# Reordering of the layer-norm, weight-load, attention and feed-forward pipelines, and a new statistics path for the final layer norm

A Trainium2 kernel in raw Bass, reviewed for correctness before it was run.

## The reference

~~~python
import math
import jax, jax.numpy as jnp
from jax import lax
import numpy as np
D_MODEL = 1024
BATCH = 1
SEQ = 1024
DEPTH = 1
CHUNK = 64
Q_BLOCK = 128
A_HEADS = 8
A_HEAD_DIM = 64
B_Q_HEADS = 16
B_KV_HEADS = 2
B_GROUP = B_Q_HEADS // B_KV_HEADS
B_HEAD_DIM = 64
WINDOW = 128
WINDOW_CHUNKS = WINDOW // CHUNK
NUM_BUCKETS = 32
MAX_DISTANCE = 128
TOTAL_HEADS = A_HEADS + B_Q_HEADS
D_FF = 4 * D_MODEL
DEEPNORM_ALPHA = (2 * DEPTH) ** 0.25
DEEPNORM_BETA = (8 * DEPTH) ** -0.25
LN_EPS = 1e-5
NEG_INF = -1e30
A_QK_WIDTH = A_HEADS * 2 * A_HEAD_DIM
A_V_WIDTH = A_HEADS * 2 * A_HEAD_DIM
B_Q_WIDTH = B_Q_HEADS * B_HEAD_DIM
B_KV_WIDTH = B_KV_HEADS * B_HEAD_DIM
IN_WIDTH = 2 * A_QK_WIDTH + A_V_WIDTH + B_Q_WIDTH + 2 * B_KV_WIDTH + 2 * D_MODEL
kernel_name = 'hybrid_diffattn_swa_sink_gated_deepnorm'
def _split_points():
    sizes = (A_QK_WIDTH, A_QK_WIDTH, A_V_WIDTH, B_Q_WIDTH, B_KV_WIDTH, B_KV_WIDTH, D_MODEL, D_MODEL)
    pts, acc = [], 0
    for s in sizes[:-1]:
        acc += s
        pts.append(acc)
    return pts
def layer_norm(x, g, b):
    xf = x.astype(jnp.float32)
    mu = jnp.mean(xf, axis=-1, keepdims=True)
    var = jnp.mean(jnp.square(xf - mu), axis=-1, keepdims=True)
    y = (xf - mu) * lax.rsqrt(var + LN_EPS) * g.astype(jnp.float32) + b.astype(jnp.float32)
    return y.astype(x.dtype)
def t5_bucket(rel):
    half = NUM_BUCKETS // 2
    max_exact = half // 2
    sign = jnp.where(rel > 0, half, 0)
    n = jnp.abs(rel)
    nf = jnp.maximum(n, 1).astype(jnp.float32)
    large = max_exact + (jnp.log(nf / max_exact) / math.log(MAX_DISTANCE / max_exact) * (half - max_exact)).astype(jnp.int32)
    large = jnp.minimum(large, half - 1)
    return sign + jnp.where(n < max_exact, n, large)
def diff_attention(q, k, v, bias_table, lam, subln_g, lambda_init):
    bsz, s_len = q.shape[0], q.shape[1]
    nblk = s_len // Q_BLOCK
    scale = A_HEAD_DIM ** -0.5
    kpos = jnp.arange(s_len)
    kchunk = kpos // CHUNK
    vf = v.astype(jnp.float32)
    tbl = bias_table.astype(jnp.float32)
    def block(i):
        qb = lax.dynamic_slice_in_dim(q, i * Q_BLOCK, Q_BLOCK, axis=1)
        qpos = i * Q_BLOCK + jnp.arange(Q_BLOCK)
        bias = jnp.transpose(tbl[t5_bucket(kpos[None, :] - qpos[:, None])], (2, 0, 1))
        mask = kchunk[None, :] <= (qpos // CHUNK)[:, None]
        s = jnp.einsum('bqhmd,bkhmd->bhmqk', qb, k).astype(jnp.float32) * scale + bias[None, :, None]
        s = jnp.where(mask, s, NEG_INF)
        p = jax.nn.softmax(s, axis=-1)
        attn = p[:, :, 0] - lam * p[:, :, 1]
        return jnp.einsum('bhqk,bkhe->bqhe', attn, vf)
    o = lax.map(block, jnp.arange(nblk))
    o = jnp.moveaxis(o, 0, 1).reshape(bsz, s_len, A_HEADS, 2 * A_HEAD_DIM)
    o = o * lax.rsqrt(jnp.mean(jnp.square(o), axis=-1, keepdims=True) + LN_EPS) * subln_g.astype(jnp.float32)
    o = o * (1.0 - lambda_init)
    return o.reshape(bsz, s_len, A_HEADS * 2 * A_HEAD_DIM).astype(q.dtype)
def window_attention(q, k, v, bias_table, sinks):
    bsz, s_len = q.shape[0], q.shape[1]
    nblk = s_len // Q_BLOCK
    scale = B_HEAD_DIM ** -0.5
    def band(t):
        tp = jnp.pad(t, ((0, 0), (Q_BLOCK, 0), (0, 0), (0, 0)))
        tb = tp.reshape(bsz, nblk + 1, Q_BLOCK, B_KV_HEADS, B_HEAD_DIM)
        return jnp.concatenate([tb[:, :-1], tb[:, 1:]], axis=2)
    kb, vb = band(k), band(v)
    qb = q.reshape(bsz, nblk, Q_BLOCK, B_KV_HEADS, B_GROUP, B_HEAD_DIM)
    qi = jnp.arange(Q_BLOCK)
    kj = jnp.arange(2 * Q_BLOCK) - Q_BLOCK
    bias = bias_table.astype(jnp.float32)[t5_bucket(kj[None, :] - qi[:, None])]
    bias = bias.reshape(Q_BLOCK, 2 * Q_BLOCK, B_KV_HEADS, B_GROUP).transpose(2, 3, 0, 1)
    qc = qi // CHUNK
    kc = jnp.floor_divide(kj, CHUNK)
    local = (kc[None, :] <= qc[:, None]) & (qc[:, None] - kc[None, :] < WINDOW_CHUNKS)
    valid = (jnp.arange(nblk)[:, None] * Q_BLOCK + kj[None, :]) >= 0
    mask = local[None] & valid[:, None, :]
    s = jnp.einsum('bnqgrd,bnkgd->bngrqk', qb, kb).astype(jnp.float32) * scale + bias
    s = jnp.where(mask[None, :, None, None], s, NEG_INF)
    sink = sinks.astype(jnp.float32).reshape(B_KV_HEADS, B_GROUP)[None, None, :, :, None, None]
    m = jnp.maximum(jnp.max(s, axis=-1, keepdims=True), sink)
    e = jnp.exp(s - m)
    p = e / (jnp.sum(e, axis=-1, keepdims=True) + jnp.exp(sink - m))
    o = jnp.einsum('bngrqk,bnkgd->bnqgrd', p, vb.astype(jnp.float32))
    return o.reshape(bsz, s_len, B_Q_WIDTH).astype(q.dtype)
def setup_inputs(seed: int = 0) -> dict:
    key = jax.random.key(seed)
    ks = jax.random.split(key, 24)
    nrm = jax.random.normal
    f_in = D_MODEL ** -0.5
    col_scale = jnp.concatenate([
        jnp.ones((2 * A_QK_WIDTH,)), jnp.full((A_V_WIDTH,), DEEPNORM_BETA),
        jnp.ones((B_Q_WIDTH + B_KV_WIDTH,)), jnp.full((B_KV_WIDTH,), DEEPNORM_BETA),
        jnp.ones((2 * D_MODEL,))]) * f_in
    return {
        'x': nrm(ks[0], (BATCH, SEQ, D_MODEL)),
        'ln_in_g': 1.0 + 0.02 * nrm(ks[1], (D_MODEL,)),
        'ln_in_b': 0.02 * nrm(ks[2], (D_MODEL,)),
        'rel_bias': 0.5 * nrm(ks[3], (NUM_BUCKETS, TOTAL_HEADS)),
        'w_in': nrm(ks[4], (DEPTH, D_MODEL, IN_WIDTH)) * col_scale,
        'lambda_q1': 0.1 * nrm(ks[5], (DEPTH, A_HEAD_DIM)),
        'lambda_k1': 0.1 * nrm(ks[6], (DEPTH, A_HEAD_DIM)),
        'lambda_q2': 0.1 * nrm(ks[7], (DEPTH, A_HEAD_DIM)),
        'lambda_k2': 0.1 * nrm(ks[8], (DEPTH, A_HEAD_DIM)),
        'subln_g': 1.0 + 0.02 * nrm(ks[9], (DEPTH, 2 * A_HEAD_DIM)),
        'sinks': 0.5 * nrm(ks[10], (DEPTH, B_Q_HEADS)),
        'w_branch_a': nrm(ks[11], (DEPTH, A_V_WIDTH, D_MODEL)) * (DEEPNORM_BETA * A_V_WIDTH ** -0.5),
        'w_branch_b': nrm(ks[12], (DEPTH, B_Q_WIDTH, D_MODEL)) * (DEEPNORM_BETA * B_Q_WIDTH ** -0.5),
        'w_out': nrm(ks[13], (DEPTH, D_MODEL, D_MODEL)) * (DEEPNORM_BETA * f_in),
        'ln1_g': 1.0 + 0.02 * nrm(ks[14], (DEPTH, D_MODEL)),
        'ln1_b': 0.02 * nrm(ks[15], (DEPTH, D_MODEL)),
        'w_ff1': nrm(ks[16], (DEPTH, D_MODEL, D_FF)) * (DEEPNORM_BETA * f_in),
        'w_ff2': nrm(ks[17], (DEPTH, D_FF, D_MODEL)) * (DEEPNORM_BETA * D_FF ** -0.5),
        'ln2_g': 1.0 + 0.02 * nrm(ks[18], (DEPTH, D_MODEL)),
        'ln2_b': 0.02 * nrm(ks[19], (DEPTH, D_MODEL)),
    }
def reference(x, ln_in_g, ln_in_b, rel_bias, w_in, lambda_q1, lambda_k1, lambda_q2, lambda_k2, subln_g, sinks, w_branch_a, w_branch_b, w_out, ln1_g, ln1_b, w_ff1, w_ff2, ln2_g, ln2_b):
    bsz, s_len, _ = x.shape
    pts = _split_points()
    h = layer_norm(x, ln_in_g, ln_in_b)
    for l in range(DEPTH):
        lambda_init = 0.8 - 0.6 * math.exp(-0.3 * l)
        proj = h @ w_in[l]
        qa, ka, va, qb, kb, vb, ga, gb = jnp.split(proj, pts, axis=-1)
        lam = (jnp.exp(jnp.sum(lambda_q1[l].astype(jnp.float32) * lambda_k1[l].astype(jnp.float32)))
               - jnp.exp(jnp.sum(lambda_q2[l].astype(jnp.float32) * lambda_k2[l].astype(jnp.float32)))
               + lambda_init)
        ya = diff_attention(
            qa.reshape(bsz, s_len, A_HEADS, 2, A_HEAD_DIM),
            ka.reshape(bsz, s_len, A_HEADS, 2, A_HEAD_DIM),
            va.reshape(bsz, s_len, A_HEADS, 2 * A_HEAD_DIM),
            rel_bias[:, :A_HEADS], lam, subln_g[l], lambda_init)
        yb = window_attention(
            qb.reshape(bsz, s_len, B_KV_HEADS, B_GROUP, B_HEAD_DIM),
            kb.reshape(bsz, s_len, B_KV_HEADS, B_HEAD_DIM),
            vb.reshape(bsz, s_len, B_KV_HEADS, B_HEAD_DIM),
            rel_bias[:, A_HEADS:], sinks[l])
        merged = jax.nn.sigmoid(ga) * (ya @ w_branch_a[l]) + jax.nn.sigmoid(gb) * (yb @ w_branch_b[l])
        h = layer_norm(DEEPNORM_ALPHA * h + merged @ w_out[l], ln1_g[l], ln1_b[l])
        u = jnp.square(jax.nn.relu(h @ w_ff1[l]))
        h = layer_norm(DEEPNORM_ALPHA * h + u @ w_ff2[l], ln2_g[l], ln2_b[l])
    return h
_drawn_inputs = setup_inputs
def setup_inputs(seed=0):
    import zlib
    import numpy as np
    out = dict(_drawn_inputs(seed))
    spreads = {}
    factors = {'lambda_q1': 200.0,
     'lambda_k1': 5.041,
     'lambda_q2': 7.362,
     'lambda_k2': 8.0,
     'subln_g': 26.971,
     'sinks': 200.0,
     'w_branch_b': 14.882,
     'ln1_g': 7.881,
     'ln1_b': 7.885,
     'ln2_g': 24.738,
     'ln2_b': 24.024}
    for name, (base, spread) in spreads.items():
        noise = np.random.default_rng([zlib.crc32(name.encode()), seed]).standard_normal(out[name].shape)
        drawn = base * np.exp(spread * noise) if base else spread * noise
        out[name] = __import__('jax').numpy.asarray(drawn.astype(out[name].dtype))
    for name, factor in factors.items():
        out[name] = (out[name] * factor).astype(out[name].dtype)
    return out
~~~

## The kernel before

This version passed the check below.

Parts that the change does not touch are left out, as marked.

~~~python
import math
from contextlib import ExitStack
import numpy as np
import concourse.bass as bass
from concourse import mybir
F32 = mybir.dt.float32
F32R = mybir.dt.float32r
ALU = mybir.AluOpType
ACT = mybir.ActivationFunctionType
P = 128
SEQ = 1024
DM = 1024
KT = DM // P
NT = SEQ // P
HALF = 512
CHUNK = 64
HD = 64
A_HEADS = 8
B_HEADS = 16
B_PAIRS = B_HEADS // 2
BUCKETS = 32
D_FF = 4 * DM
FF_STEPS = D_FF // (2 * P)
ALPHA = 2.0 ** 0.25
EPS = 1e-5
MASKED = -1e30
LAMBDA_INIT = 0.2
SCALE = HD ** -0.5
LINE = 384
NEAR = 255
Q_A, K_A, V_A, Q_B, K_B, V_B, G_A, G_B = 0, 1024, 2048, 3072, 4096, 4224, 4352, 5376
TILES = ([(k, h) for h in range(A_HEADS) for k in ("qa", "ka", "va")]
# ... lines 33 to 35 left out
TILE = {t: n for n, t in enumerate(TILES)}
FREED_BY_ACT = ("va", "vb", "ga", "gb")
# ... lines 38 to 41 left out
BATCHES = []
# ... lines 43 to 45 left out
    for _i in range(NT):
        if _i == 0:
            if _h > 0:
                BATCHES += [("pa", _h - 1, NT - 1, b) for b in range(2)]
            BATCHES += [("va", _h, b) for b in range(2)]
        else:
            BATCHES += [("pa", _h, _i - 1, b) for b in range(1 + (_i - 1) // 4)]
BATCHES += [("pa", A_HEADS - 1, NT - 1, b) for b in range(2)]
BATCHES += [("vb", 0, b) for b in range(2)]
BATCHES += [("pb", j, s, b) for j in range(B_PAIRS) for s in range(NT // 2) for b in range(2)]
BATCHES += [(kind, t, b) for kind in ("yb", "ya", "h1") for t in range(NT) for b in range(2)]
BATCH = {b: n for n, b in enumerate(BATCHES)}
SCORES = [("a", h, i, m, c) for h in range(A_HEADS) for i in range(NT) for c in range(1 + i // 4) for m in range(2)]
SCORES += [("b", j, s, m, 0) for j in range(B_PAIRS) for s in range(NT // 2) for m in range(2)]
SCORE = {s: n for n, s in enumerate(SCORES)}
HALVES = [1, 1, 1, 1, 2, 2, 2, 2]
def program(nc, x, ln_in_g, ln_in_b, rel_bias, w_in, lambda_q1, lambda_k1, lambda_q2, lambda_k2, subln_g, sinks,
            w_branch_a, w_branch_b, w_out, ln1_g, ln1_b, w_ff1, w_ff2, ln2_g, ln2_b, bucket_onehot, identity, out):
    h_spill = nc.dram_tensor("h_spill", (SEQ, DM), F32, kind="Internal").ap()
    o_spill = nc.dram_tensor("o_spill", (SEQ, DM), F32, kind="Internal").ap()
    mix_spill = nc.dram_tensor("mix_spill", (KT, P, SEQ), F32, kind="Internal").ap()
    bias_line = nc.dram_tensor("bias_line", (A_HEADS + B_HEADS, LINE), F32, kind="Internal").ap()
    bias_rows = nc.dram_tensor("bias_rows", (A_HEADS + B_HEADS, P, LINE), F32, kind="Internal").ap()
    with ExitStack() as ctx:
        def sb(name, shape, dt=F32):
            return ctx.enter_context(nc.sbuf_tensor(name, shape, dt))
        def sem(name):
            return ctx.enter_context(nc.semaphore(name))
        y_at = -(-nc.sbuf_base // 32) * 32
        y = [sb("y_hi", [P, KT, SEQ], F32R), sb("y_lo", [P, KT, SEQ], F32R)]
        aux = [nc.alloc_sbuf_tensor_at(f"aux{i}", [P, 2, SEQ], F32, offset=y_at + (i * KT + 6) * SEQ * 4) for i in range(2)]
# ... lines 77 to 126 left out
        banks = [ctx.enter_context(nc.psum_tensor(f"bank{i}", [P, HALF], F32)) for i in range(8)]
        GEMM, SC, TR, PV = banks[0:2], banks[2:5], banks[5:7], banks[7]
        RING = [banks[2], banks[3], banks[4], banks[7]]
# ... lines 130 to 183 left out
        w2_loaded = sem("w2_loaded")
        w2_hi = sem("w2_hi")
        w2_lo = sem("w2_lo")
        u_full_done = sem("u_full_done")
        u_hi = sem("u_hi")
        u_lo = sem("u_lo")
        lam_act = sem("lam_act")
        lam_dve = sem("lam_dve")
        eps_ready = sem("eps_ready")
        dve_chain = sem("dve_chain")
        act_chain = sem("act_chain")
        pool_chain = sem("pool_chain")
        stored = sem("stored")
        y_norm = sem("y_norm")
        sq_done = sem("sq_done")
        block = ctx.enter_context(nc.Block())
        def w_source(kind, n):
            cols = {"qa": Q_A, "ka": K_A, "va": V_A, "kb": K_B, "vb": V_B, "ga": G_A, "gb": G_B}
            if kind == "qb":
                src = w_in[0].rearrange("(t p) c -> p t c", p=P)
                return [(w_raw[:, :, g * HD:(g + 1) * HD],
                         src[:, :, Q_B + (n + 8 * g) * HD:Q_B + (n + 8 * g + 1) * HD]) for g in range(2)]
            if kind == "mb":
                return [(w_raw[g * HD:(g + 1) * HD, :, :],
                         w_branch_b[0, g * HALF:(g + 1) * HALF, n * P:(n + 1) * P].rearrange("(t p) c -> p t c", p=HD))
                        for g in range(2)]
            if kind in cols:
                src = w_in[0, :, cols[kind] + n * P:cols[kind] + (n + 1) * P]
            elif kind == "ma":
                src = w_branch_a[0, :, n * P:(n + 1) * P]
            else:
# ... lines 215 to 255 left out
        def _(sp):
            def load_weights(n):
                if n >= 1:
                    sp.wait_ge(w_lo_done, n)
                for dst, src in w_source(*TILES[n]):
                    sp.dma_start(dst, src).then_inc(raw_loaded, 16)
            def constants(signal, *pairs):
                for dst, src in pairs:
                    sp.dma_start(dst, src).then_inc(signal, 16)
            for t in range(NT):
                sp.dma_start(res[:, t, :], x[0, t * P:(t + 1) * P, :]).then_inc(x_loaded[t], 16)
                if t == 0:
                    sp.dma_start(ln_in[0], row(ln_in_g)).then_inc(ln_in_loaded, 16)
                    sp.dma_start(ln_in[1], row(ln_in_b)).then_inc(ln_in_loaded, 16)
                if t == 1:
                    constants(table_loaded, (ident[:, :], identity), (onehot, bucket_onehot), (table, rel_bias))
                if t == 2:
                    load_weights(0)
            constants(const_loaded, (sink, row(sinks)), (sub_g, subln_g.rearrange("o e -> e o")),
                      *[(lam_rows[:, n, :], row(a)) for n, a in enumerate((lambda_q1, lambda_k1, lambda_q2, lambda_k2))])
            load_weights(1)
            sp.wait_ge(line_sb_done, 1)
            sp.dma_start(bias_line, line_sb).then_inc(line_dram, 16)
            sp.wait_ge(line_dram, 16)
            for g in range(3):
                sp.dma_start(bias_rows[8 * g:8 * g + 8],
                             bass.AP(bias_line.tensor, 8 * g * LINE, [[LINE, 8], [0, P], [1, LINE]])).then_inc(rows_dram[g], 16)
            def skewed(head, first, n):
                return bass.AP(bias_rows.tensor, head * P * LINE + NEAR + first, [[LINE - 1, P], [1, n]])
            def load_bias_a(h):
                if h >= 2:
                    sp.wait_ge(scores_read, SCORE[("a", h - 1, 0, 0, 0)])
# ... lines 288 to 295 left out
            for t in range(NT):
                sp.wait_ge(ln_done, t + 1)
                sp.dma_start(h_spill[t * P:(t + 1) * P, :], res[:, t, :]).then_inc(spilled, 16)
            for n in range(2, len(TILES)):
                kind, i = TILES[n]
# ... lines 301 to 311 left out
                if n >= 3 and TILES[n - 3][0] == "mb":
                    c = TILES[n - 3][1]
                    sp.wait_ge(freed_dve, freed(False, 2 * (n - 3) + 1))
                    sp.dma_start(mix_spill[c], mix[:, c % 4, :]).then_inc(mix_stored[c % 4], 16)
                    if c == 0:
                        for slot in range(4):
                            sp.wait_ge(o_stored[slot], 16 * A_HEADS * NT // 4)
                    sp.dma_start(res[:, c, :], o_spill[c * P:(c + 1) * P, :]).then_inc(o_loaded[c], 16)
                if kind == "ga" and i >= 4:
                    sp.wait_ge(mix_stored[i - 4], 32)
                    sp.dma_start(mix[:, i - 4, :], mix_spill[i - 4]).then_inc(mix_loaded[i - 4], 16)
                if n >= 3 and TILES[n - 3][0] == "ma" and TILES[n - 3][1] < 4:
                    c = TILES[n - 3][1]
                    sp.wait_ge(mixed, 2 * (c + 1))
                    sp.dma_start(mix[:, c, :], mix_spill[c + 4]).then_inc(mix_loaded[c], 16)
                if kind == "ma" and i == KT - 1:
                    load_weights(n + 1)
                    for t in range(NT):
                        sp.wait_ge(merged_lo, 2 * (t + 1))
                        sp.dma_start(res[:, t, :], h_spill[t * P:(t + 1) * P, :]).then_inc(res_loaded[t], 16)
                        if t < 4:
                            sp.wait_ge(mixed, 2 * (t + 5))
                        else:
                            sp.wait_ge(wo_lo[t % 2], (t - 4) // 2 + 1)
                        sp.dma_start(mix[:, t % 4, :], w_out[0, t * P:(t + 1) * P, :]).then_inc(wo_loaded[t], 16)
                    for part in wo_lo:
                        sp.wait_ge(part, KT // 2)
# ... lines 339 to 345 left out
                if kind == "ff" and i == 2:
                    sp.wait_ge(ln_done, 2 * NT)
                    sp.dma_start(ln_late[0], row(ln2_g)).then_inc(late_loaded, 16)
                    sp.dma_start(ln_late[1], row(ln2_b)).then_inc(late_loaded, 16)
            for t in range(NT):
                sp.wait_ge(ln_done, 2 * NT + t + 1)
                sp.dma_start(out[0, t * P:(t + 1) * P, :], res[:, t, :]).then_inc(stored, 16)
            sp.wait_ge(stored, 16 * NT)
            sp.wait_ge(spilled, 16 * NT)
# ... lines 355 to 358 left out
        def _(pe):
# ... lines 360 to 397 left out
            for t in range(NT):
                pe.wait_ge(ln_done, t + 1)
                for b in range(2):
                    transposes(("h0", t, b))
# ... lines 402 to 410 left out
                group(n, 1)
            def attend_a(h, i):
                n = h * NT + i
                pe.wait_ge(tr_lo, BATCH[("pa", h, i, i // 4)] + 1)
                if n:
                    pe.wait_ge(pv_read, n)
                for t in range(i + 1):
                    pe.matmul(PV[:, 0:2 * P], pT[0][:, t, :], v_a[:, t, :, :], start=t == 0, stop=False)
                    mm = pe.matmul(PV[:, 0:P], pT[1][:, t, :], v_a[:, t, 0, :], start=False, stop=t == i)
                mm.then_inc(pv_done, 1)
            for h in range(A_HEADS):
                at = 0
                for i in range(NT):
                    if i == 0:
                        pe.wait_ge(freed_dve, freed(False, 2 * TILE[("ka", h)] + 1))
                    for c in range(1 + i // 4):
                        scores("a", h, i, c, [(slice(i * P, (i + 1) * P), slice(c * HALF, min((c + 1) * HALF, (i + 1) * P)), 0)])
                    prev = (h, i - 1) if i else (h - 1, NT - 1)
                    if prev[0] >= 0:
                        pe.wait_ge(probs_ready, prev[0] * NT + prev[1] + 1)
                        for b in range(1 + prev[1] // 4):
                            transposes(("pa",) + prev + (b,))
                    for _ in range(HALVES[i]):
                        n = 3 * (h + 1) + at // 4
                        group(n, at // 2 % 2, range(at % 2 * 4, at % 2 * 4 + 4))
                        at += 1
                    if prev[0] >= 0:
                        attend_a(*prev)
                    if i == 0:
                        pe.wait_ge(freed_act, freed(True, 2 * TILE[("va", h)] + 1))
                        for b in range(2):
                            transposes(("va", h, b))
            pe.wait_ge(probs_ready, A_HEADS * NT)
            for b in range(2):
                transposes(("pa", A_HEADS - 1, NT - 1, b))
            attend_a(A_HEADS - 1, NT - 1)
            pe.wait_ge(freed_act, freed(True, 2 * TILE[("vb", 0)] + 1))
            for b in range(2):
# ... lines 449 to 496 left out
                        group(TILE[("m" + kind, c)], half)
            ring = 0
            pe.wait_ge(merged_lo, 2 * KT)
            for t in range(NT + 1):
                if t < NT:
                    for half in range(2):
                        if ring >= 4:
                            pe.wait_ge(ring_read, ring - 3)
                        for n in range(KT):
                            if ring == 0:
                                pe.wait_ge(wo_lo[n % 2], n // 2 + 1)
                            mm = three(RING[ring % 4][:, :], [a[:, n, t * P:(t + 1) * P] for a in hT],
                                       [a[:, n, half * HALF:(half + 1) * HALF] for a in y], n == 0, n == KT - 1)
                        mm.then_inc(ring_done, 1)
                        ring += 1
                if t >= 1:
                    pe.wait_ge(ln_done, NT + t)
                    for b in range(2):
                        transposes(("h1", t - 1, b))
            for s in range(FF_STEPS + 1):
                if s < FF_STEPS:
                    for n in range(2):
                        for half in range(2):
                            if s == 0 and n == 0:
                                pe.wait_ge(tr_lo, BATCH[("h1", 4 * half + 3, 1)] + 1)
                            group(TILE[("ff", 2 * s + n)], half)
                if s >= 1:
                    o = (s - 1) % 2
                    pe.wait_ge(u_lo, 4 * s)
                    pe.wait_ge(w2_lo, s)
                    for t in range(NT):
                        for half in range(2):
                            pe.wait_ge(ring_read, ring - 3)
                            for n in range(2):
                                mm = three(RING[ring % 4][:, :], [a[:, o, n, t * P:(t + 1) * P] for a in u],
                                           [a[:, o, n, half * HALF:(half + 1) * HALF] for a in w2], n == 0, n == 1)
                            mm.then_inc(ring_done, 1)
                            ring += 1
        @block.scalar
        def _(act):
            ticks = [0]
            splits = [0]
            def link(ins):
                ticks[0] += 1
                ins.then_inc(act_chain, 1)
                act.wait_ge(act_chain, ticks[0])
            def split_weights(upto):
                while splits[0] <= min(upto, len(TILES) - 1):
                    n = splits[0]
# ... lines 546 to 549 left out
                    splits[0] += 1
            def batch_hi(batch, scale=1.0):
                act.wait_ge(tr_done, BATCH[batch] + 1)
                for dst, src in batch_views(batch, 0):
                    ins = act.activation(dst, src, ACT.Copy, scale=scale)
                ins.then_inc(tr_hi, 1)
            def group_hi(n, half):
                kind, h = TILES[n]
                g = 2 * n + half
                act.wait_ge(gemm_done, g + 1)
                cols = slice(half * HALF, (half + 1) * HALF)
                src = GEMM[g % 2][:, :]
                if kind in ("qa", "qb"):
                    act.activation(q[0][:, h % 2, cols], src, ACT.Copy, scale=SCALE).then_inc(qk_hi, 1)
                elif kind in ("ka", "kb"):
                    act.activation(k[0][:, h % 2, cols], src, ACT.Copy).then_inc(qk_hi, 1)
                elif kind in ("va", "vb"):
                    act.activation(vT[:, cols], src, ACT.Copy).then_inc(freed_act, 1)
                else:
                    act.activation(res[:, h, cols], src, ACT.Sigmoid).then_inc(freed_act, 1)
            def root(n, t):
                act.wait_ge(var_ready, n + 1)
                act.activation(std[:, n % 2:n % 2 + 1], mean_var[:, 2 * (n % 2) + 1:2 * (n % 2) + 2], ACT.Sqrt, bias=eps).then_inc(std_done, 1)
                act.activation(res[:, t, :], res[:, t, :], ACT.Identity, bias=neg_mean[:, n % 2:n % 2 + 1]).then_inc(ln_centred, 1)
            act.wait_ge(eps_ready, 1)
            for t in range(NT):
                root(t, t)
                if t == 0:
                    act.wait_ge(line_done, 1)
                    act.activation(line_sb, GEMM[0][0:A_HEADS + B_HEADS, 0:LINE], ACT.Copy).then_inc(line_sb_done, 1)
                if t in (1, 2):
                    split_weights(t - 1)
                if t >= 2:
                    for b in range(2):
                        batch_hi(("h0", t - 2, b))
            for t in (NT - 2, NT - 1):
                for b in range(2):
                    batch_hi(("h0", t, b))
            act.wait_ge(lam_dve, 1)
            act.activation(lam_e[:, 2:4], lam_e[:, 0:2], ACT.Exp).then_inc(lam_act, 1)
            for n in range(3):
                if n >= 1:
                    split_weights(n + 1)
                for half in range(2):
                    group_hi(n, half)
            def store_rows(n):
                h, i = n // NT, n % NT
                act.wait_ge(o_scaled, n + 1)
                act.dma_start(o_spill[i * P:(i + 1) * P, h * P:(h + 1) * P], o_rows[:, n % 4, :]).then_inc(o_stored[n % 4], 16)
            def out_rows(n, h, i):
                act.wait_ge(pv_read, n + 1)
                act.wait_ge(inv_ready, n + 1)
                if n >= 4:
                    act.wait_ge(o_stored[n % 4], 16 * (n // 4))
                act.activation(o_rows[:, n % 4, :], o_sum[:, n % 2, 0:P], ACT.Copy, scale=inv[:, i % 2, 0:1]).then_inc(o_scaled, 1)
                if n >= 1:
                    act.wait_ge(sq_done, n)
                act.activation(unused[:, :], o_sum[:, n % 2, 0:P], ACT.Square, scale=inv[:, i % 2, 0:1],
                               accum_out=sq_sum[:, i, h:h + 1]).then_inc(sq_done, 1)
                if n >= 1:
                    store_rows(n - 1)
# ... lines 611 to 662 left out
            for b in range(2):
                batch_hi(("pb", B_PAIRS - 1, NT // 2 - 1, b))
            act.wait_ge(sq_done, A_HEADS * NT)
            act.activation(sq_sum[:, :, :], sq_sum[:, :, :], ACT.Sqrt, bias=eps, scale=1.0 / P).then_inc(y_norm, 1)
            for kind in ("b", "a"):
                for c in range(KT):
# ... lines 669 to 674 left out
                for c in range(KT):
                    split_weights(TILE[("m" + kind, c)] + 1)
                    if kind == "a":
                        for half in range(2):
                            act.wait_ge(mixed, 2 * c + half + 1)
                            cols = slice(half * HALF, (half + 1) * HALF)
                            act.activation(hT[0][:, c, cols], res[:, c, cols], ACT.Copy).then_inc(merged_hi, 1)
            act.wait_ge(gemm_done, 2 * TILE[("ma", KT - 1)] + 2)
            for n in range(KT):
                act.wait_ge(wo_loaded[n], 16)
                act.activation(y[0][:, n, :], mix[:, n % 4, :], ACT.Copy).then_inc(wo_hi, 1)
            for t in range(NT):
                root(NT + t, t)
# ... lines 688 to 691 left out
                batch_hi(("h1", NT - 1, b))
            for s in range(FF_STEPS):
                act.wait_ge(w2_loaded, 16 * (s + 1))
                if s == 0:
                    act.wait_ge(ring_done, 2 * NT)
                if s >= 2:
                    act.wait_ge(ring_done, 2 * NT + (s - 1) * 2 * NT)
                act.activation(w2[0][:, s % 2], w2_raw, ACT.Copy).then_inc(w2_hi, 1)
                for n in range(2):
                    split_weights(TILE[("ff", 2 * s + n)] + 1)
                    for half in range(2):
                        act.wait_ge(u_full_done, 4 * s + 2 * n + half + 1)
                        cols = slice(half * HALF, (half + 1) * HALF)
                        act.activation(u[0][:, s % 2, n, cols], u_full[:, n, cols], ACT.Copy).then_inc(u_hi, 1)
            for t in range(NT):
                root(2 * NT + t, t)
        @block.gpsimd
        def _(pool):
            ticks = [0]
            splits = [0]
            def link(ins):
                ticks[0] += 1
                ins.then_inc(pool_chain, 1)
                pool.wait_ge(pool_chain, ticks[0])
            def split_weights(upto):
                while splits[0] <= min(upto, len(TILES) - 1):
                    n = splits[0]
                    pool.wait_ge(w_hi_done, n + 1)
                    pool.tensor_tensor(w[1][:, n % 2], w_raw[:, :, :], w[0][:, n % 2].bitcast(F32), ALU.subtract).then_inc(w_lo_done, 1)
                    splits[0] += 1
            def gain(n, g, t):
                pool.wait_ge(ln_centred, n + 1)
                pool.tensor_tensor(res[:, t, :], res[:, t, :], g, ALU.mult).then_inc(ln_gain, 1)
            def bias_a_rest(h):
                slot = h % 2
                pool.wait_ge(bias_loaded[slot], 16 * (h // 2 + 1))
                pool.tensor_copy(bias_a[:, slot, 0:SEQ - 2 * P], bias_a[:, slot, SEQ - 2 * P:SEQ - 2 * P + 1].broadcast_to([P, SEQ - 2 * P])).then_inc(bias_ready, 1)
            pool.memset(eps, EPS).then_inc(eps_ready, 1)
            pool.wait_ge(ln_in_loaded, 32)
            for t in range(NT):
                gain(t, ln_in[0], t)
                if t in (1, 2):
                    split_weights(t - 1)
            bias_a_rest(0)
            for n in range(2, TILE[("gb", 1)] + 1):
                split_weights(n)
                kind, i = TILES[n]
                if kind == "qa" and i >= 1:
                    bias_a_rest(i)
                if kind == "vb":
                    pass
                j = n - TILE[("qb", 0)] - 2
                if n == TILE[("qb", 1)]:
                    pool.wait_ge(probs_ready, A_HEADS * NT)
                    pool.wait_ge(tr_done, BATCH[("pa", A_HEADS - 1, NT - 1, 1)] + 1)
                    pool.memset(s_b[:, :, :, :, 0:CHUNK], 0.0).then_inc(sb_zero, 1)
                if j >= 0:
                    for s in range(NT // 2):
# ... lines 750 to 752 left out
                        pool.tensor_tensor(res[:, 2 * s:2 * s + 2, j * P:(j + 1) * P].rearrange("p b (m e) -> p b m e", m=2),
                                           o_sum[:, o % 2, :].rearrange("p (b m e) -> p b m e", b=2, m=2),
                                           inv4[:, o % 2, :].rearrange("p (b m) -> p b m", b=2).unsqueeze(3).broadcast_to([P, 2, 2, HD]),
                                           ALU.mult).then_inc(o_scaled, 1)
            for n in range(TILE[("gb", 2)], TILE[("ff", 0)] + 1):
                split_weights(n)
            for n in range(0, KT, 2):
                pool.wait_ge(wo_hi, n + 1)
                pool.tensor_tensor(y[1][:, n, :], mix[:, n % 4, :], y[0][:, n, :].bitcast(F32), ALU.subtract).then_inc(wo_lo[0], 1)
            pool.wait_ge(late_loaded, 32)
            for t in range(NT):
# ... lines 764 to 778 left out
        def _(dve):
            ticks = [0]
            def link(ins):
                ticks[0] += 1
                ins.then_inc(dve_chain, 1)
                dve.wait_ge(dve_chain, ticks[0])
            def batch_lo(batch, scale=None):
                dve.wait_ge(tr_hi, BATCH[batch] + 1)
                for (dst, src), (hi, _) in zip(batch_views(batch, 1), batch_views(batch, 0)):
# ... lines 788 to 792 left out
            def qk_lo(n, half):
# ... lines 794 to 799 left out
                hi = dst[0][:, h % 2, cols].bitcast(F32)
                dve.scalar_tensor_tensor(dst[1][:, h % 2, cols], src, SCALE if dst is q else 1.0, hi, ALU.mult, ALU.subtract).then_inc(freed_dve, 1)
            def moments(n, t):
                s = n % 2
                for half in range(2):
                    ins = dve.bn_stats(stats[:, 6 * half:6 * half + 6], res[:, t, half * HALF:(half + 1) * HALF])
                link(ins)
                link(dve.bn_aggr(mean_var[:, 2 * s:2 * s + 2], stats))
                dve.tensor_scalar(neg_mean[:, s:s + 1], mean_var[:, 2 * s:2 * s + 1], -1.0, None, ALU.mult).then_inc(var_ready, 1)
            def norm(n, t, shift):
                s = n % 2
                dve.wait_ge(std_done, n + 1)
                link(dve.reciprocal(rstd[:, s:s + 1], std[:, s:s + 1]))
                dve.wait_ge(ln_gain, n + 1)
                dve.scalar_tensor_tensor(res[:, t, :], res[:, t, :], rstd[:, s:s + 1], shift, ALU.mult, ALU.add).then_inc(ln_done, 1)
            for t in range(NT + 1):
                if t < NT:
# ... lines 817 to 844 left out
            def sum_halves(n):
# ... lines 846 to 848 left out
                if 2 <= n < A_HEADS * NT + 2:
                    dve.wait_ge(sq_done, min(n - 1, A_HEADS * NT))
                if n < A_HEADS * NT:
                    dve.tensor_reduce(o_sum[:, n % 2, 0:P], PV[:, 0:2 * P].rearrange("p (r e) -> p e r", r=2),
                                      mybir.AxisListType.X, ALU.add).then_inc(pv_read, 1)
                else:
                    dve.tensor_reduce(o_sum[:, n % 2, :].rearrange("p (c e) -> p c e", e=HD),
                                      PV[:, :].rearrange("p (c r e) -> p c e r", r=2, e=HD),
                                      mybir.AxisListType.X, ALU.add).then_inc(pv_read, 1)
            for h in range(A_HEADS):
                at = 0
                dve.wait_ge(bias_ready, h + 1)
                link(dve.memset(bias_a[0:CHUNK, h % 2, SEQ - CHUNK:SEQ], MASKED))
                for i in range(NT):
# ... lines 863 to 869 left out
                    for c in range(chunks):
                        for m in range(2):
# ... lines 872 to 875 left out
                            dve.tensor_tensor_reduce(out=s_a[:, slot, m, lo:hi], in0=SC[n % 3][:, 0:hi - lo],
                                                     in1=bias_a[:, h % 2, off + lo:off + hi], scale=1.0, scalar=MASKED,
                                                     op0=ALU.add, op1=ALU.max, accum_out=mx[:, slot, m, c:c + 1]).then_inc(scores_read, 1)
                    dve.wait_ge(scores_read, SCORE[("a", h, i, 1, chunks - 1)] + 1)
                    if chunks == 2:
                        link(dve.tensor_tensor(mx[:, slot, :, 0], mx[:, slot, :, 0], mx[:, slot, :, 1], ALU.max))
                    dve.tensor_scalar(neg_max[:, slot, :], mx[:, slot, :, 0], -1.0, None, ALU.mult).then_inc(max_ready, 1)
                    if prev[0] >= 0:
                        for b in range(1 + prev[1] // 4):
                            batch_lo(("pa",) + prev + (b,))
                    dve.wait_ge(exp_done, step + 1)
                    if step >= 2:
                        dve.wait_ge(sq_done, step - 1)
                    link(dve.reciprocal(inv[:, slot, :], sums[:, slot, :]))
                    link(dve.scalar_tensor_tensor(coef[:, slot:slot + 1], sums[:, slot, 0:1], neg_lam, inv[:, slot, 1:2], ALU.mult, ALU.mult))
                    p = [s_a[:, slot, m, 0:(i + 1) * P] for m in range(2)]
                    dve.scalar_tensor_tensor(p[0], p[1], coef[:, slot:slot + 1], p[0], ALU.mult, ALU.add).then_inc(probs_ready, 1)
                    dve.sem_inc(inv_ready, 1)
                    for _ in range(HALVES[i]):
# ... lines 895 to 908 left out
            for j in range(B_PAIRS):
# ... lines 910 to 912 left out
                for s in range(NT // 2):
# ... lines 914 to 930 left out
                    link(dve.tensor_tensor(mx4[:, slot, :], mx4[:, slot, :], sinks_j, ALU.max))
                    dve.tensor_scalar(neg_max4[:, slot, :], mx4[:, slot, :], -1.0, None, ALU.mult).then_inc(max_ready, 1)
                    dve.wait_ge(max_ready, A_HEADS * NT + step + 1)
                    dve.tensor_tensor(esink4[:, slot, :], sinks_j, neg_max4[:, slot, :], ALU.add).then_inc(sink_ready, 1)
                    if prev[0] >= 0:
                        for b in range(2):
# ... lines 937 to 948 left out
            def gated(kind, c, half, dst):
                g = 2 * TILE[(kind, c)] + half
                cols = slice(half * HALF, (half + 1) * HALF)
                dve.wait_ge(gemm_done, g + 1)
                dve.tensor_tensor(dst[:, c % 4 if dst is mix else c, cols], GEMM[g % 2][:, :], res[:, c, cols], ALU.mult).then_inc(freed_dve, 1)
            def merged_low(n):
                c, cols = n // 2, slice(n % 2 * HALF, (n % 2 + 1) * HALF)
                dve.wait_ge(merged_hi, n + 1)
                dve.tensor_tensor(hT[1][:, c, cols], res[:, c, cols], hT[0][:, c, cols].bitcast(F32), ALU.subtract).then_inc(merged_lo, 1)
            for c in range(KT):
                for b in range(2):
# ... lines 960 to 980 left out
            for c in range(KT):
                for half in range(2):
# ... lines 983 to 986 left out
                    dve.wait_ge(freed_dve, freed(False, 2 * TILE[("ma", c)] + half))
                    dve.tensor_tensor(res[:, c, cols], res[:, c, cols], mix[:, c % 4, cols], ALU.add).then_inc(mixed, 1)
                    if c or half:
                        merged_low(2 * c + half - 1)
            merged_low(2 * KT - 1)
            for n in range(1, KT, 2):
                dve.wait_ge(wo_hi, n + 1)
                dve.tensor_tensor(y[1][:, n, :], mix[:, n % 4, :], y[0][:, n, :].bitcast(F32), ALU.subtract).then_inc(wo_lo[1], 1)
            ring = 0
            for t in range(NT):
                dve.wait_ge(res_loaded[t], 16)
                for half in range(2):
                    cols = slice(half * HALF, (half + 1) * HALF)
                    dve.wait_ge(ring_done, ring + 1)
                    dve.scalar_tensor_tensor(res[:, t, cols], res[:, t, cols], ALPHA, RING[ring % 4][:, :], ALU.mult, ALU.add).then_inc(ring_read, 1)
                    ring += 1
                dve.wait_ge(ring_read, ring)
                moments(NT + t, t)
                if t == 1:
# ... lines 1006 to 1015 left out
            for s in range(FF_STEPS + 1):
                if s < FF_STEPS:
                    for n in range(2):
                        for half in range(2):
                            g = 2 * TILE[("ff", 2 * s + n)] + half
                            cols = slice(half * HALF, (half + 1) * HALF)
                            dve.wait_ge(gemm_done, g + 1)
                            if s >= 1:
                                dve.wait_ge(u_lo, 4 * (s - 1) + 2 * n + half + 1)
                            dve.tensor_scalar(u_full[:, n, cols], GEMM[g % 2][:, :], 0.0, None, ALU.max).then_inc(freed_dve, 1)
                            dve.wait_ge(freed_dve, freed(False, g))
                            dve.tensor_tensor(u_full[:, n, cols], u_full[:, n, cols], u_full[:, n, cols], ALU.mult).then_inc(u_full_done, 1)
                if s >= 1:
                    for t in range(NT):
                        for half in range(2):
                            cols = slice(half * HALF, (half + 1) * HALF)
                            dve.wait_ge(ring_done, ring + 1)
                            if s == 1:
                                dve.scalar_tensor_tensor(res[:, t, cols], res[:, t, cols], ALPHA, RING[ring % 4][:, :], ALU.mult, ALU.add).then_inc(ring_read, 1)
                            else:
                                dve.tensor_tensor(res[:, t, cols], res[:, t, cols], RING[ring % 4][:, :], ALU.add).then_inc(ring_read, 1)
                            ring += 1
                        if s == FF_STEPS:
                            dve.wait_ge(ring_read, ring)
                            moments(2 * NT + t, t)
                            if t == 1:
                                dve.wait_ge(late_loaded, 64)
                            if t >= 1:
                                norm(2 * NT + t - 1, t - 1, ln_late[1])
            norm(3 * NT - 1, NT - 1, ln_late[1])
_INS = ['x', 'ln_in_g', 'ln_in_b', 'rel_bias', 'w_in', 'lambda_q1', 'lambda_k1', 'lambda_q2', 'lambda_k2', 'subln_g',
        'sinks', 'w_branch_a', 'w_branch_b', 'w_out', 'ln1_g', 'ln1_b', 'w_ff1', 'w_ff2', 'ln2_g', 'ln2_b']
def bucket_table():
    rel = np.arange(LINE) - NEAR
    half, exact = BUCKETS // 2, BUCKETS // 4
    n = np.abs(rel)
    far = np.log(np.maximum(n, 1).astype(np.float32) / np.float32(exact)) / np.float32(math.log(128 / exact))
    far = np.minimum(exact + (far * np.float32(half - exact)).astype(np.int32), half - 1)
    bucket = np.where(rel > 0, half, 0) + np.where(n < exact, n, far)
    return (np.arange(BUCKETS)[:, None] == bucket[None, :]).astype(np.float32)
def kernel(**inputs):
# ... lines 1057 to 1063 left out
    for name in _INS + list(constants):
        a = _np.ascontiguousarray(inputs[name] if name in inputs else constants[name])
        arrays[f"in_{name}_dram"] = a
        args.append(nc.dram_tensor(f"in_{name}_dram", a.shape, _mybir.dt.from_np(a.dtype), kind="ExternalInput").ap())
    args.append(nc.dram_tensor("out_0_dram", (1, SEQ, DM), _mybir.dt.float32, kind="ExternalOutput").ap())
# ... lines 1069 to 1072 left out
~~~

## The change

The change shortens stalls at several hand-overs. Weight tile 0 is loaded and split later so that the first layer norm gets the queues. Score block 1 is issued after the previous block's transposes, the projection half-groups are redistributed over the query blocks, and the `h1` transposes run one step later behind the output projection. In the last layer norm, `bn_stats` is replaced by row sums that fall out of the final residual add. ScalarE then centres the row, squares it with an accumulator output, and takes the root of the scaled sum plus eps.

~~~diff
--- before.py
+++ after.py
@@ -57,9 +57,9 @@
 BATCH = {b: n for n, b in enumerate(BATCHES)}
 SCORES = [("a", h, i, m, c) for h in range(A_HEADS) for i in range(NT) for c in range(1 + i // 4) for m in range(2)]
 SCORES += [("b", j, s, m, 0) for j in range(B_PAIRS) for s in range(NT // 2) for m in range(2)]
 SCORE = {s: n for n, s in enumerate(SCORES)}
-HALVES = [1, 1, 1, 1, 2, 2, 2, 2]
+HALVES = [2, 1, 1, 1, 1, 2, 2, 2]
 def program(nc, x, ln_in_g, ln_in_b, rel_bias, w_in, lambda_q1, lambda_k1, lambda_q2, lambda_k2, subln_g, sinks,
             w_branch_a, w_branch_b, w_out, ln1_g, ln1_b, w_ff1, w_ff2, ln2_g, ln2_b, bucket_onehot, identity, out):
     h_spill = nc.dram_tensor("h_spill", (SEQ, DM), F32, kind="Internal").ap()
     o_spill = nc.dram_tensor("o_spill", (SEQ, DM), F32, kind="Internal").ap()
@@ -195,8 +195,9 @@
         pool_chain = sem("pool_chain")
         stored = sem("stored")
         y_norm = sem("y_norm")
         sq_done = sem("sq_done")
+        mean_ready = sem("mean_ready")
         block = ctx.enter_context(nc.Block())
         def w_source(kind, n):
             cols = {"qa": Q_A, "ka": K_A, "va": V_A, "kb": K_B, "vb": V_B, "ga": G_A, "gb": G_B}
             if kind == "qb":
@@ -268,9 +269,9 @@
                     sp.dma_start(ln_in[0], row(ln_in_g)).then_inc(ln_in_loaded, 16)
                     sp.dma_start(ln_in[1], row(ln_in_b)).then_inc(ln_in_loaded, 16)
                 if t == 1:
                     constants(table_loaded, (ident[:, :], identity), (onehot, bucket_onehot), (table, rel_bias))
-                if t == 2:
+                if t == 4:
                     load_weights(0)
             constants(const_loaded, (sink, row(sinks)), (sub_g, subln_g.rearrange("o e -> e o")),
                       *[(lam_rows[:, n, :], row(a)) for n, a in enumerate((lambda_q1, lambda_k1, lambda_q2, lambda_k2))])
             load_weights(1)
@@ -422,15 +423,18 @@
                 at = 0
                 for i in range(NT):
                     if i == 0:
                         pe.wait_ge(freed_dve, freed(False, 2 * TILE[("ka", h)] + 1))
-                    for c in range(1 + i // 4):
+                    def block_a(c):
                         scores("a", h, i, c, [(slice(i * P, (i + 1) * P), slice(c * HALF, min((c + 1) * HALF, (i + 1) * P)), 0)])
+                    block_a(0)
                     prev = (h, i - 1) if i else (h - 1, NT - 1)
                     if prev[0] >= 0:
                         pe.wait_ge(probs_ready, prev[0] * NT + prev[1] + 1)
                         for b in range(1 + prev[1] // 4):
                             transposes(("pa",) + prev + (b,))
+                    if i >= 4:
+                        block_a(1)
                     for _ in range(HALVES[i]):
                         n = 3 * (h + 1) + at // 4
                         group(n, at // 2 % 2, range(at % 2 * 4, at % 2 * 4 + 4))
                         at += 1
@@ -508,16 +512,20 @@
                             mm = three(RING[ring % 4][:, :], [a[:, n, t * P:(t + 1) * P] for a in hT],
                                        [a[:, n, half * HALF:(half + 1) * HALF] for a in y], n == 0, n == KT - 1)
                         mm.then_inc(ring_done, 1)
                         ring += 1
-                if t >= 1:
-                    pe.wait_ge(ln_done, NT + t)
+                if t >= 2:
+                    pe.wait_ge(ln_done, NT + t - 1)
                     for b in range(2):
-                        transposes(("h1", t - 1, b))
+                        transposes(("h1", t - 2, b))
             for s in range(FF_STEPS + 1):
                 if s < FF_STEPS:
                     for n in range(2):
                         for half in range(2):
+                            if s == 0 and n == 0 and half == 1:
+                                pe.wait_ge(ln_done, 2 * NT)
+                                for b in range(2):
+                                    transposes(("h1", NT - 1, b))
                             if s == 0 and n == 0:
                                 pe.wait_ge(tr_lo, BATCH[("h1", 4 * half + 3, 1)] + 1)
                             group(TILE[("ff", 2 * s + n)], half)
                 if s >= 1:
@@ -570,16 +578,24 @@
             def root(n, t):
                 act.wait_ge(var_ready, n + 1)
                 act.activation(std[:, n % 2:n % 2 + 1], mean_var[:, 2 * (n % 2) + 1:2 * (n % 2) + 2], ACT.Sqrt, bias=eps).then_inc(std_done, 1)
                 act.activation(res[:, t, :], res[:, t, :], ACT.Identity, bias=neg_mean[:, n % 2:n % 2 + 1]).then_inc(ln_centred, 1)
+            def centre_last(t):
+                n = 2 * NT + t
+                act.wait_ge(mean_ready, t + 1)
+                act.activation(res[:, t, :], res[:, t, :], ACT.Identity, bias=neg_mean[:, n % 2:n % 2 + 1]).then_inc(ln_centred, 1)
+                act.wait_ge(ln_centred, n + 1)
+                act.activation(mix[:, 2, :], res[:, t, :], ACT.Square, accum_out=mean_var[:, 2 * (n % 2) + 1:2 * (n % 2) + 2]).then_inc(sq_done, 1)
+                act.wait_ge(sq_done, A_HEADS * NT + t + 1)
+                act.activation(std[:, n % 2:n % 2 + 1], mean_var[:, 2 * (n % 2) + 1:2 * (n % 2) + 2], ACT.Sqrt, bias=eps, scale=1.0 / DM).then_inc(std_done, 1)
             act.wait_ge(eps_ready, 1)
             for t in range(NT):
                 root(t, t)
                 if t == 0:
                     act.wait_ge(line_done, 1)
                     act.activation(line_sb, GEMM[0][0:A_HEADS + B_HEADS, 0:LINE], ACT.Copy).then_inc(line_sb_done, 1)
-                if t in (1, 2):
-                    split_weights(t - 1)
+                if t in (5, 7):
+                    split_weights(t // 6)
                 if t >= 2:
                     for b in range(2):
                         batch_hi(("h0", t - 2, b))
             for t in (NT - 2, NT - 1):
@@ -703,9 +719,9 @@
                         act.wait_ge(u_full_done, 4 * s + 2 * n + half + 1)
                         cols = slice(half * HALF, (half + 1) * HALF)
                         act.activation(u[0][:, s % 2, n, cols], u_full[:, n, cols], ACT.Copy).then_inc(u_hi, 1)
             for t in range(NT):
-                root(2 * NT + t, t)
+                centre_last(t)
         @block.gpsimd
         def _(pool):
             ticks = [0]
             splits = [0]
@@ -729,10 +745,11 @@
             pool.memset(eps, EPS).then_inc(eps_ready, 1)
             pool.wait_ge(ln_in_loaded, 32)
             for t in range(NT):
                 gain(t, ln_in[0], t)
-                if t in (1, 2):
-                    split_weights(t - 1)
+                if t == 5:
+                    split_weights(0)
+            split_weights(1)
             bias_a_rest(0)
             for n in range(2, TILE[("gb", 1)] + 1):
                 split_weights(n)
                 kind, i = TILES[n]
@@ -1031,14 +1048,18 @@
                             cols = slice(half * HALF, (half + 1) * HALF)
                             dve.wait_ge(ring_done, ring + 1)
                             if s == 1:
                                 dve.scalar_tensor_tensor(res[:, t, cols], res[:, t, cols], ALPHA, RING[ring % 4][:, :], ALU.mult, ALU.add).then_inc(ring_read, 1)
+                            elif s < FF_STEPS:
+                                dve.tensor_tensor(res[:, t, cols], res[:, t, cols], RING[ring % 4][:, :], ALU.add).then_inc(ring_read, 1)
                             else:
-                                dve.tensor_tensor(res[:, t, cols], res[:, t, cols], RING[ring % 4][:, :], ALU.add).then_inc(ring_read, 1)
+                                dve.tensor_tensor_reduce(out=res[:, t, cols], in0=res[:, t, cols], in1=RING[ring % 4][:, :], scale=1.0, scalar=0.0,
+                                                         op0=ALU.add, op1=ALU.add, accum_out=stats[:, half:half + 1]).then_inc(ring_read, 1)
                             ring += 1
                         if s == FF_STEPS:
                             dve.wait_ge(ring_read, ring)
-                            moments(2 * NT + t, t)
+                            link(dve.tensor_tensor(stats[:, 2:3], stats[:, 0:1], stats[:, 1:2], ALU.add))
+                            dve.tensor_scalar(neg_mean[:, t % 2:t % 2 + 1], stats[:, 2:3], -1.0 / DM, None, ALU.mult).then_inc(mean_ready, 1)
                             if t == 1:
                                 dve.wait_ge(late_loaded, 64)
                             if t >= 1:
                                 norm(2 * NT + t - 1, t - 1, ln_late[1])
~~~

## The check

The check is the build for the chip, then a run in the instruction-level simulator with its race detector on. The run must end, and the outputs must be finite and agree with the reference within bounds. The ways it can end:

A. it passes
B. a data race: two accesses to the same memory (SBUF, PSUM or DRAM) that nothing orders, a PSUM bank conflict among them
C. a semaphore race: a wait that different increments can meet, or an increment or clear that is not ordered with a wait and can change what the wait sees
D. deadlock or hang: instructions wait on each other for ever, whether the build finds the cycle, the simulator stops, or the run times out
E. NaN or inf turns up in an output or on the way
F. wrong values: finite, but they differ from the reference by more than the check allows
G. a read of memory that was never written or still holds another tile's data, or an access out of bounds
H. the build refuses the kernel: no space, an operand or instruction that the hardware rules do not allow, or a check of the builder such as low-precision accumulation
I. the chip stops the program with an error

## The review, before the run

**Final layer norm, `res[:, t, :]` (least trusted).** In `root`, the Identity that centres the row is ScalarE's last access to it, so `ln_centred` is a safe hand-over to GpSimd. `centre_last` keeps `.then_inc(ln_centred, 1)` on the Identity. It then waits `act.wait_ge(ln_centred, n + 1)` and reads the row again: `act.activation(mix[:, 2, :], res[:, t, :], ACT.Square, ...)`.

GpSimd's `gain` is unchanged: `pool.wait_ge(ln_centred, n + 1)`, then an in-place `pool.tensor_tensor(res[:, t, :], res[:, t, :], g, ALU.mult)`. The final loop on GpSimd is not shown, but the diff does not touch it. `norm` still needs `ln_gain` at `n + 1`, and `gain` is the visible source of that.

With t = 0, n = 16, the 17th `ln_centred` increment releases both the ScalarE read and the GpSimd write of `res[:, 0, :]`. The new `sq_done` count (65 for t = 0) is waited on only by ScalarE. `std_done` reaches only VectorE, whose `norm` comes after the gain. `late_loaded` was satisfied long before. No visible wait makes GpSimd follow the Square. The Square could also sum gained values, with `ln2_g` about 24 times its usual size. The gain needs to wait for `sq_done`, or `ln_centred` must be raised after the Square.

**Other operands of that path.**
- `stats[:, 0:2]`: two reduces, then `dve.wait_ge(ring_read, ring)`, then a linked add. Safe.
- `neg_mean` and `std` slots: reuse at t + 2 follows `norm(t)`, which waited for `std_done`. Safe.
- `mean_var` variance column: Square to Sqrt is ordered by `sq_done`. The next use is two rows later. Safe.
- `mix[:, 2, :]` as scratch: even if `u_full` or `w2_raw` share it, `mean_ready` follows `ring_done`, and PE had already waited for the last `u_lo` and `w2_lo`. Safe.
- `sq_done` starts this phase at 64, so waits of `64 + t + 1` are exact. `mean_ready` has one increment per t.
- Numerics: sum of squares times `1.0 / DM` plus eps is the right variance. The reduce takes one PSUM operand.

**HALVES.** Both lists sum to 12, so each head still issues three tiles × two halves × two K parts. The first qa group now ends at i = 0. It writes q slot `(h+1)%2`, last read by head h−1's scores, which precede it on PE. Its GEMM bank was already needed at i = 0 before the change.

**Score block 1 after transposes.** SCORE order is preserved. VectorE reads block 1 before `batch_lo(prev)`, but at most two batches are transposed in between. The two TR banks were released in the preceding VectorE step, so no cycle appears.

**Weights 0 and 1.** SP loads tile 0 at t = 4. ScalarE splits it at t = 5 (`5 // 6 = 0`), and GpSimd follows after gain 5. That raises `w_lo_done` and releases load 1. ScalarE splits tile 1 at t = 7 (`7 // 6 = 1`), after root 7, so GpSimd's gains 6 and 7 are not blocked.

**h1 transposes.** Loop trips t = 2..8 cover rows 0..6, and row 7 goes before ff half 1. PE trip t+1 needs `ring_read` of at most 2t, which VectorE has passed before it can wait for row t−1. Half 0 reads only rows 0..3, guarded by `tr_lo` of `("h1", 3, 1)`. Batch order stays monotone.

**Build and uninitialised reads.** Every new operand is written first, shapes match, and one semaphore is added. Nothing here looks refusable.

The earlier phases look ordered, so the first fault should be the Square against the gain on the first row of the last layer norm.

A 6%, B 84%, C 1%, D 3%, E 1%, F 3%, G 1%, H 1%, I 0%.

Forecast: B

## The result

The version failed with a data race.

~~~text
RaceCondition: Single-core race (core 0)
WRITE(res) without proper synchronization with prior op READ(res) which is Activation instruction #1069, but this WRITE is only synchronized with Activation instructions through #1068.
Prior Instruction I-13689 : ACT Activation wait:S[ln_centred]>=17 out=[dt.float32@mix_set+2048:[[4096, 128], [1, 1024]], dt.float32@small_set+25:[[240, 128], [1, 1]]] in=[dt.float32@res_set:[[8192, 128], [1, 1024]], 0, 1, 0] func=ActivationFunctionType.Square  update:S[sq_done]++1
Current Instruction I-14252 :  PL TensorTensor wait:S[ln_centred]>=17 out=[dt.float32@res_set:[[8192, 128], [1, 1024]]] in=[dt.float32@res_set:[[8192, 128], [1, 1024]], dt.float32@o_buf_set:[[1024, 128], [1, 1024]]] op=AluOpType.mult  update:S[ln_gain]++1
~~~

## The repair

A later version passed the same check. Against the failing version:

~~~diff
--- before.py
+++ after.py
@@ -730,19 +730,19 @@
                 ins.then_inc(pool_chain, 1)
                 pool.wait_ge(pool_chain, ticks[0])
             def split_weights(upto):
                 while splits[0] <= min(upto, len(TILES) - 1):
                     n = splits[0]
                     pool.wait_ge(w_hi_done, n + 1)
                     pool.tensor_tensor(w[1][:, n % 2], w_raw[:, :, :], w[0][:, n % 2].bitcast(F32), ALU.subtract).then_inc(w_lo_done, 1)
                     splits[0] += 1
             def gain(n, g, t):
-                pool.wait_ge(ln_centred, n + 1)
+                pool.wait_ge(ln_centred if n < 2 * NT else std_done, n + 1)
                 pool.tensor_tensor(res[:, t, :], res[:, t, :], g, ALU.mult).then_inc(ln_gain, 1)
             def bias_a_rest(h):
                 slot = h % 2
                 pool.wait_ge(bias_loaded[slot], 16 * (h // 2 + 1))
                 pool.tensor_copy(bias_a[:, slot, 0:SEQ - 2 * P], bias_a[:, slot, SEQ - 2 * P:SEQ - 2 * P + 1].broadcast_to([P, SEQ - 2 * P])).then_inc(bias_ready, 1)
             pool.memset(eps, EPS).then_inc(eps_ready, 1)
             pool.wait_ge(ln_in_loaded, 32)
             for t in range(NT):
                 gain(t, ln_in[0], t)
~~~

## Why

**The fault.** The final layer norm replaced `root` by `centre_last`, which added a ScalarE read of the row after the Identity that centres it. The hand-over semaphore stayed on the first access:

- `act.activation(res[:, t, :], res[:, t, :], ACT.Identity, bias=...).then_inc(ln_centred, 1)`
- `act.wait_ge(ln_centred, n + 1)`
- `act.activation(mix[:, 2, :], res[:, t, :], ACT.Square, ...).then_inc(sq_done, 1)`

GpSimd's `gain` was left unchanged: it waits `pool.wait_ge(ln_centred, n + 1)` and then multiplies `res[:, t, :]` in place by the layer-norm gain.

**The count.** `root` raises `ln_centred` once per call. It runs for n = 0 to 7 and n = 8 to 15, so the semaphore stands at 16. In `centre_last(0)`, n = 2 * 8 + 0 = 16, and the Identity makes it 17. Both the Square and `gain` for n = 16 wait for 17, and the tool prints `S[ln_centred]>=17` on both instructions.

The same increment therefore releases a reader and a writer of the same row on two engines. The message places the write as synchronized "only" through Activation instruction #1068, with the Square at #1069. By code order the ScalarE instruction just before the Square is the Identity that raises `ln_centred`. The operands agree with row 0: `res_set` has no offset, `mix_set+2048` is row 2 of 1024 columns, and `bitcast`-free float32 patterns cover 1024 elements.

In the old `root` this hand-over was sound, because the Identity was ScalarE's last access to the row before `gain`.

**The repair.** One line changes: `pool.wait_ge(ln_centred if n < 2 * NT else std_done, n + 1)`. For n of 16 and above, `gain` now waits for the Sqrt of the same row. That Sqrt carries `.then_inc(std_done, 1)` and follows `act.wait_ge(sq_done, A_HEADS * NT + t + 1)`. For t = 0 this is 65: the 64 Squares of the attention heads plus this one. So a `std_done` of 17 implies the Square has completed, and the Square itself waited for the Identity. The chain Identity, Square, Sqrt, `gain` is complete.

This cures the fault, since the read is finished before the write starts. It adds no cycle in the lines shown: the Sqrt's own wait is on `sq_done`, the ScalarE instructions before it in `centre_last` wait on `mean_ready` and `ln_centred`, and none of these needs the gain of the same row, while VectorE's `norm` waits on `std_done` and then `ln_gain`.

The condition `n < 2 * NT` is needed. In `root` the Sqrt that raises `std_done` comes before the Identity, so there `std_done` would not cover the centring write. `ln_centred` remains the right semaphore for the first two layer norms.

**What has nothing to do with it.** The repair touches only `gain`, and the repaired version passes. The rest of the change is the same in both versions and is cleared by that run for this check: the new `HALVES`, the later weight loads and splits, score block 1 after the transposes, the delayed `h1` transposes, and the row sums from `tensor_tensor_reduce`.

**Not settled.** The failing run reported the first row, and it does not show rows 1 to 7, though the code gives each the same pair of waits. It also does not show whether the output would have been wrong.

## On a chip

The hazard is real, because ScalarE and GpSimd run independently and nothing holds the gain back while the Square reads; if GpSimd's writes got ahead, the variance would include the gain and the row would be scaled wrongly with no error raised. Harm is not certain: the Trainium skill's "ScalarE: Activation LUTs" and "GPSIMD Engine Reference" give about 0.83 ns per element for ScalarE against about 2.6 cycles at 1.2 GHz for a two-input GpSimd op, so a Square that starts first or together would tend to stay ahead. No chip run is shown.

## The review in hindsight

The forecast was right in letter, engines, buffer and row. The deciding step was to compare the last access in `root` with that in `centre_last`. In the first, the Identity ends ScalarE's use of the row; in the second, the Square follows the increment, while `gain` still waits on the same value. The review counted "the 17th `ln_centred` increment" for n = 16, which is the value the tool prints on both instructions.

It also asked whether another wait could order the two, and closed `sq_done`, `std_done` and `late_loaded` one by one, so the conclusion rested on more than the missing wait.

One suggested remedy is incomplete as worded: "or `ln_centred` must be raised after the Square". ScalarE itself runs `act.wait_ge(ln_centred, n + 1)` before the Square. Moving the increment to the Square alone would leave ScalarE waiting for an increment that only its own later instruction makes. That remedy would need a wait for the Identity's completion or an explicit drain between Identity and Square (not run). The first suggestion, to wait for `sq_done`, was sound in aim; the repair reaches the same point through `std_done`.

## What to carry to other kernels

When a change adds a further read of a buffer after the instruction that signals its release, find every engine that waits on that signal, and check whether any of them overwrites the buffer. A semaphore raised by the first of two accesses does not cover the second. Move the consumer's wait to a signal raised when the last access completes, or by an instruction that itself waited for that completion. If the signal serves several phases, check the instruction order in each phase, as `std_done` came after ScalarE's last use of the row in `centre_last` but before the centring write in `root`.
